# A change to a kernel

A Trainium2 kernel in Tile for eight cores. Each change is traced through the code before it is run; then its result is given, and at the end why.

## The inputs

From the reference program:

~~~python
D_MODEL = 1024
BATCH = 1
SEQ = 1024
DEPTH = 1
CHUNK = 64
Q_BLOCK = 128
HEAD_DIM = D_MODEL // 16
N_HEADS_DIFF = D_MODEL // 256
N_HEADS_SB = D_MODEL // 128
DIFF_QK_WIDTH = N_HEADS_DIFF * 2 * HEAD_DIM
DIFF_V_WIDTH = N_HEADS_DIFF * 2 * HEAD_DIM
SB_WIDTH = N_HEADS_SB * HEAD_DIM
N_BRANCHES = 2
IN_WIDTH = 2 * DIFF_QK_WIDTH + DIFF_V_WIDTH + 3 * SB_WIDTH + N_BRANCHES * D_MODEL
D_FF = ((8 * D_MODEL // 3 + 255) // 256) * 256
CONV_WIDTH = 3
N_BUCKETS = 32
MAX_DISTANCE = 128
NORM_EPS = 1e-6
kernel_name = "hybrid_diff_stickbreak_convffn_block"
_drawn_inputs = setup_float32
def setup_float32(seed: int = 0) -> dict:
    key = jax.random.key(0)
    ks = jax.random.split(key, 20)
    f32 = jnp.float32
    nrm = lambda k, shape, s: jax.random.normal(k, shape, f32) * s
    return {
        "x": nrm(ks[0], (BATCH, SEQ, D_MODEL), 1.0),
        "norm_mix_g": 1.0 + nrm(ks[1], (DEPTH, D_MODEL), 0.02),
        "w_in": nrm(ks[2], (DEPTH, D_MODEL, IN_WIDTH), D_MODEL ** -0.5),
        "diff_lambda_q1": nrm(ks[3], (DEPTH, HEAD_DIM), 0.1),
        "diff_lambda_k1": nrm(ks[4], (DEPTH, HEAD_DIM), 0.1),
        "diff_lambda_q2": nrm(ks[5], (DEPTH, HEAD_DIM), 0.1),
        "diff_lambda_k2": nrm(ks[6], (DEPTH, HEAD_DIM), 0.1),
        "diff_subln_g": 1.0 + nrm(ks[7], (DEPTH, 2 * HEAD_DIM), 0.02),
        "rel_bias": nrm(ks[8], (N_BUCKETS, N_HEADS_DIFF), 0.5),
        "w_branch_diff": nrm(ks[9], (DEPTH, DIFF_V_WIDTH, D_MODEL), DIFF_V_WIDTH ** -0.5),
        "w_branch_sb": nrm(ks[10], (DEPTH, SB_WIDTH, D_MODEL), SB_WIDTH ** -0.5),
        "w_out": nrm(ks[11], (DEPTH, D_MODEL, D_MODEL), D_MODEL ** -0.5),
        "norm_ffn_g": 1.0 + nrm(ks[12], (DEPTH, D_MODEL), 0.02),
        "w_ffn_up": nrm(ks[13], (DEPTH, D_MODEL, 2 * D_FF), D_MODEL ** -0.5),
        "ffn_conv_w": nrm(ks[14], (DEPTH, CONV_WIDTH, D_FF), CONV_WIDTH ** -0.5),
        "ffn_conv_b": nrm(ks[15], (DEPTH, D_FF), 0.02),
        "w_ffn_down": nrm(ks[16], (DEPTH, D_FF, D_MODEL), D_FF ** -0.5),
        "norm_final_g": 1.0 + nrm(ks[17], (D_MODEL,), 0.02),
    }
def setup_float32(seed=0):
    import zlib
    import numpy as np
    out = dict(_drawn_inputs(seed))
    spreads = {}
    factors = {'norm_mix_g': 2.876,
     'diff_lambda_q1': 4.769,
     'diff_lambda_k1': 3.463,
     'diff_lambda_q2': 8.0,
     'diff_subln_g': 6.245,
     'norm_ffn_g': 4.03,
     'ffn_conv_b': 5.586,
     'norm_final_g': 2.871}
    for name, (base, spread) in spreads.items():
        noise = np.random.default_rng([zlib.crc32(name.encode()), seed]).standard_normal(out[name].shape)
        drawn = base * np.exp(spread * noise) if base else spread * noise
        out[name] = __import__('jax').numpy.asarray(drawn.astype(out[name].dtype))
    for name, factor in factors.items():
        out[name] = (out[name] * factor).astype(out[name].dtype)
    return out
def setup_inputs():
    return {k: jnp.asarray(v).astype(jnp.bfloat16) for k, v in setup_float32(0).items()}
~~~

## The kernel

This version passes the check below. Parts that the changes do not touch are left out, as marked.

~~~python
import contextlib
import math
import numpy as np
import concourse.bass as bass
from concourse import mybir
from concourse.replica_groups import get_cc_xor_peer_info
BF = mybir.dt.bfloat16
F32 = mybir.dt.float32
ACT = mybir.ActivationFunctionType
ALU = mybir.AluOpType
AX = mybir.AxisListType
ET = mybir.EngineType
D = 1024
S = 1024
FF = 2816
FH = FF // 2
NT = FH // 128
EPS = 1e-6
NEG = -30000.0
GROUP = [list(range(8))]
def input_shard_spec():
    return {
        "x": (None, ("core_a", "core_b", "hbm"), None),
        "rel_bias": (None, ("core_a", "core_b")),
        "w_ffn_down": (None, "hbm", None),
    }
def _bucket(rel):
    n = abs(rel)
    v = n if n < 8 else min(8 + int(math.floor(2.0 * math.log2(n / 8.0) + 1e-9)), 15)
    return v + (16 if rel > 0 else 0)
def carve(region, off, shape, dt=BF):
    n = (2 if dt == F32 else 1) * int(np.prod(shape))
    v = region[:, off : off + n]
    if dt == F32:
        v = v.bitcast(F32)
    if len(shape) > 1:
        names = "abc"[: len(shape)]
        v = v.rearrange("p (%s) -> p %s" % (" ".join(names), " ".join(names)), **{k: d for k, d in zip(names, shape)})
    return v
def kernel(tc, ins, outs):
    nc = tc.nc
    pid = nc.partition_id()
    par = pid % 2
# ... lines 44 to 53 left out
    with contextlib.ExitStack() as es:
# ... lines 55 to 58 left out
        small = es.enter_context(tc.sbuf_pool(name="small", bufs=4))
        dram = es.enter_context(tc.tile_pool(name="dram", bufs=1, space=bass.MemoryType.DRAM))
        ps1 = es.enter_context(tc.psum_pool(name="ps1", bufs=1))
        def psA(shape=(128, 512), dt=F32):
            return ps1.tile(list(shape), dt, name="psA", tag="A", bufs=3)
        def psG(shape=(128, 512), dt=F32):
            return ps1.tile(list(shape), dt, name="psG", tag="G", bufs=1)
        def psS(shape=(128, 1024), dt=F32):
            return ps1.tile(list(shape), dt, name="psS", tag="S", bufs=2)
        RA = act.tile([128, 8192], BF, name="RA")
        RB = act.tile([128, 8192], BF, name="RB")
        wgm = wts.tile([128, 16384], BF, name="wgm")
        wbx = wts.tile([128, 16384], BF, name="wbx")
        wq = wts.tile([128, 8, 128], BF, name="wq")
        wk = wts.tile([128, 8, 128], BF, name="wk")
        wv = wts.tile([128, 8, 128], BF, name="wv")
        wa = wts.tile([128, 8, FH], BF, name="wa")
        wb = wts.tile([128, 8, FH], BF, name="wb")
# ... lines 77 to 82 left out
        xo = act.tile([128, D], BF, name="xo")
        rrow = act.tile([2, 8, 128], BF, name="rrow")
        qT = act.tile([128, S], BF, name="qT")
        kd = act.tile([128, S], BF, name="kd")
        ks = act.tile([128, S], BF, name="ks")
        V = act.tile([128, 3, 8, 64], BF, name="V")
        dV = act.tile([128, 8, 64], BF, name="dV")
        sp0 = act.tile([128, 2048], BF, name="sp0")
        tg = act.tile([128, 2048], BF, name="tg")
        RC = act.tile([128, 4096], BF, name="RC")
        asum = [carve(RC, 2048, [4, 512]), carve(RA, 0, [8, 512])]
        sp = [carve(sp0, 0, [4, 512]), carve(RA, 4096, [8, 512])]
        E = [carve(RC, 0, [4, 512]), carve(RB, 2048, [8, 512])]
        snd = act.tile([128, 8, 128], BF, name="snd")
        rcv = act.tile([128, 8, 128], BF, name="rcv")
        snds = act.tile([128, 8, 64], BF, name="snds")
        rcvs = act.tile([128, 8, 64], BF, name="rcvs")
        hown = act.tile([128, 8, 128], BF, name="hown")
        h2own = act.tile([128, 8, 132], BF, name="h2own")
        h2par = act.tile([128, 8, 132], BF, name="h2par")
        lst = act.tile([128, 8, 2], BF, name="lst")
        hx = act.tile([128, 8, 3, 2], BF, name="hx")
        hrem = act.tile([128, 8, 2], BF, name="hrem")
# ... lines 106 to 108 left out
        rpar = carve(wvf, 512, [128], F32)
        rrem = carve(wvf, 768, [2], F32)
# ... lines 111 to 114 left out
        dpsy = carve(RC, 1024, [2, 512])
        dprx = [carve(wq[:].rearrange("p a b -> p (a b)"), 512 * h, [512]) for h in range(2)]
        dpry = [carve(wk[:].rearrange("p a b -> p (a b)"), 512 * h, [512]) for h in range(2)]
        x1 = carve(RA, 4096, [D], F32)
        junk = act.tile([128, D], BF, name="junk")
        rb = carve(RA, 4096, [S], F32)
        manual = contextlib.ExitStack()
        manual.enter_context(tc.manual_schedule(engines={ET.PE, ET.Activation, ET.DVE, ET.Pool, ET.SP}))
        def wcols(off, n):
            return w_in[:, bass.ds(off, n)].rearrange("(k p) c -> p k c", p=128)
        gmr = const.tile([8, 128], BF, name="gmr")
        nc.scalar.dma_start(gmr[:], ins["norm_mix_g"][0].rearrange("(t f) -> t f", f=128))
        relb = const.tile([32, 1], BF, name="relb")
# ... lines 128 to 130 left out
        pre = const.tile([8, 1], BF, name="pre")
        nc.scalar.activation(pre[:], gmr[:, 0:1], ACT.Softplus)
        oh = const.tile([32, 384], BF, name="oh")
        bdr = dram.tile([1, 384], BF, name="bdr")
        bvec = const.tile([1, 384], BF, name="bvec")
        brev = const.tile([128, 256], BF, name="brev")
        brsrc = bass.AP(tensor=bdr[:].tensor, offset=bdr[:].offset, ap=[[1, 128], [1, 256]])
        nc.sync.dma_start(xo[:], x[:, :])
        nc.sync.dma_start(wq[:, :, 0:64], wcols(pid * 64, 64))
        nc.sync.dma_start(wq[:, :, 64:128], wcols(pid * 64 + 1536, 64))
        nc.sync.dma_start(wk[:, :, 0:64], wcols(pid * 64 + 512, 64))
        nc.sync.dma_start(wk[:, :, 64:128], wcols(pid * 64 + 2048, 64))
        coll = contextlib.ExitStack()
        cc = coll.enter_context(
            tc.collective(
                replica_groups=GROUP, alternate_barrier_sems=True, shared_outs=[hT, rrow[:], V[:, 1, :, :], rcvs[:], rcv[:]], sems=9
            )
        )
        srow, sv, sas, sad = cc.sems[5:9]
        ones = const.tile([128, 128], BF, name="ones")
        nc.vector.memset(ones[:], 1.0)
        ident = const.tile([128, 128], BF, name="ident")
        jrev = const.tile([128, 128], BF, name="jrev")
        tri = const.tile([128, 128], BF, name="tri")
        shf = const.tile([128, 128], BF, name="shf")
        shl = const.tile([128, 128], BF, name="shl")
# ... lines 157 to 166 left out
        mhalf = const.tile([128, 4], F32, name="mhalf")
        nc.vector.memset(mhalf[:], -0.5)
        epsc = const.tile([128, 1], F32, name="epsc")
        nc.vector.memset(epsc[:], EPS)
        vecs = const.tile([128, 128], BF, name="vecs")
        nc.gpsimd.memset(vecs[:], 0.0)
        warm = psG()
        for _ in range(14):
            nc.tensor.matmul(warm[:, 0:128], ones[:], ones[:], start=True, stop=True)
        gt = psA((128, 8), BF)
        nc.tensor.transpose(gt[:], gmr[:], ident[0:8, 0:8])
        gmc = const.tile([128, 8], F32, name="gmc")
        nc.vector.tensor_copy(gmc[:], gt[:])
        def rstd_from(ssq, scale, bias, width=1):
            s = small.tile([128, width], F32, name="std")
            nc.scalar.activation(s[:], ssq, ACT.Sqrt, bias=bias, scale=scale)
            r = small.tile([128, width], F32, name="rs_b")
            nc.vector.reciprocal(r[:], s[:])
            return r
        def table(func):
            nc.scalar.activation(pre[:], epsc[0:8, :], func)
        rs = const.tile([128, 8], F32, name="rs")
        pvs = {}
        def v_mm(j):
            pvs[j] = psS((128, 2, 64))
            for k in range(8):
                nc.tensor.matmul(pvs[j][:], hT[:, j, k, :], wv[:, k, :], start=k == 0, stop=k == 7)
        def v_out(j):
            nc.scalar.activation(V[:, 0:3:2, j, :], pvs.pop(j)[:], ACT.Identity, scale=rs[:, j : j + 1])
        def dv_half(h):
            j0 = 4 * h
            pd = psA((128, 4, 64))
            nc.tensor.matmul(pd[:], shf[:], V[:, 2, j0 : j0 + 4, :], start=True, stop=False)
            if j0 == 0:
                nc.tensor.matmul(pd[:, 1:4, :], shl[:], V[:, 2, 0:3, :], start=False, stop=True)
            else:
                nc.tensor.matmul(pd[:], shl[:], V[:, 2, j0 - 1 : j0 + 3, :], start=False, stop=True)
            nc.vector.tensor_copy(dV[:, j0 : j0 + 4, :], pd[:])
        def sb_z(h, i):
            nb = 4 * (h + 1)
            q0 = max(i * 128 - 512 * h, 0)
            pz = psA()
            nc.tensor.matmul(
                pz[:, q0:512], ks[:, i * 128 : (i + 1) * 128], qT[:, 512 * h + q0 : 512 * (h + 1)], start=True, stop=True
# ... lines 211 to 226 left out
        def sb_e(h, i):
            nb = 4 * (h + 1)
            q0 = max(i * 128 - 512 * h, 0)
            a0 = max((i + 1) * 128 - 512 * h, 0)
            pc = psA()
            nc.tensor.matmul(pc[:, q0:512], tri[:], sp[h][:, i, q0:512], start=True, stop=i == nb - 1)
            if i < nb - 1:
                nc.tensor.matmul(pc[:, a0:512], ones[:], asum[h][:, i, a0:512], start=False, stop=True)
            nc.scalar.activation(E[h][:, i, q0:512], pc[:, q0:512], ACT.Exp, scale=-1.0)
            if i >= 4 * h:
                blk = E[h][:, i, q0 : q0 + 128]
# ... lines 238 to 240 left out
        def sb_pv(j):
            h, c = j // 4, (j % 4) * 128
            po = psA((128, 64))
            for i in range(j, -1, -1):
                nc.tensor.matmul(po[:], E[h][:, i, c : c + 128], dV[:, i, :], start=i == j, stop=i == 0)
            nc.vector.tensor_tensor(snds[:, j, :], po[:], V[:, 2, j, :], ALU.add)
        def diff_s(j):
# ... lines 248 to 250 left out
            for c0 in range(0, n, 512):
# ... lines 252 to 256 left out
                if lo < hi:
                    off = 256 - (n - lo)
                    nc.tensor.matmul(
                        s[:, lo:hi], jrev[:], brev[:, off : off + hi - lo], start=False, stop=True, skip_group_check=True
                    )
            nm = small.tile([128, 1], F32, name="nm")
            nc.vector.tensor_reduce(nm[:], s[:, 0:n], AX.X, ALU.max, negate=True)
            return s, nm
        def diff_exp(j, s, nm):
            n = (j + 1) * 128
            p = work.tile([128, S], BF, name="p")
            rsum = small.tile([128, 1], F32, name="rsum")
            nc.scalar.activation(p[:, 0:n], s[:, 0:n], ACT.Exp, bias=nm[:], accum_out=rsum[:])
            return p, rsum
        def diff_t(j, p, rsum):
            pt = psA((128, 8, 128), BF)
            for i in range(j + 1):
                nc.tensor.transpose(pt[:, i, :], p[:, i * 128 : (i + 1) * 128], ident[:])
            pT = work.tile([128, 8, 128], BF, name="pT")
            nc.vector.tensor_copy(pT[:, 0 : j + 1, :], pt[:, 0 : j + 1, :])
            ri = small.tile([128, 1], F32, name="ri")
            nc.vector.reciprocal(ri[:], rsum[:])
            return pT, ri
        def diff_pv(j, pT, ri):
            po = psA((128, 128))
            for i in range(j + 1):
                nc.tensor.matmul(po[:], pT[:, i, :], V[:, 0:2, i, :], start=i == 0, stop=i == j)
            nc.vector.tensor_scalar(snd[:, j, :], po[:], ri[:], None, ALU.mult)
        class Gate:
            def __init__(self, c, ps=psG):
                self.c, self.ps, self.k = c, ps, 0
            def step(self, n=8):
                c = self.c
                if self.k == 0:
                    self.pg = self.ps()
                for k in range(self.k, min(self.k + n, 8)):
                    nc.tensor.matmul(self.pg[:], hown[:, k, :], wg[:, k, c * 512 : (c + 1) * 512], start=k == 0, stop=k == 7)
                self.k = min(self.k + n, 8)
            def act(self):
                assert self.k == 8
                nc.scalar.activation(tg[:, self.c * 512 : (self.c + 1) * 512], self.pg[:], ACT.Tanh, scale=rhalf[:])
        nc.gpsimd.tensor_copy(oh[:], ohf)
        pts = [psS((128, 4, 128), BF), psS((128, 4, 128), BF)]
        for k in range(8):
            nc.tensor.transpose(pts[k // 4][:, k % 4, :], xo[:, k * 128 : (k + 1) * 128], ident[:])
        def keep_warm(n):
            for _ in range(n):
                nc.tensor.matmul(warm[:], ident[:], xo[:, 0:512], start=True, stop=True)
        keep_warm(3)
        ssq = small.tile([128, 1], F32, name="ssq")
        nc.scalar.activation(junk[:], xo[:], ACT.Square, accum_out=ssq[:])
        ro = const.tile([128, 1], F32, name="ro")
        incs = []
        pieces = ((0, 1), (1, 2), (2, 4), (4, 6), (6, 8))
        for n, (k0, k1) in enumerate(pieces):
# ... lines 312 to 321 left out
            if n == 3:
                rhl = const.tile([128, 2], BF, name="rhl")
                nc.vector.tensor_copy(rhl[:, 0:1], ro[:])
                nc.vector.tensor_tensor(rhl[:, 1:2], ro[:], rhl[:, 0:1], ALU.subtract)
                prt = psA((2, 128), BF)
                nc.tensor.transpose(prt[:], rhl[:], ident[:])
                rtwo = const.tile([2, 128], BF, name="rtwo")
# ... lines 329 to 332 left out
            incs.append(
                cc.remote_dma_broadcast_einops(
                    hT[:, :, ks2, :].rearrange("p r k t -> p r (k t)"),
                    hown[:, ks2, :].rearrange("p k t -> p (k t)"),
                    remote_sem=cc.sems[n],
                    repeat="R p f -> S p R f",
                )
            )
        rhalf = const.tile([128, 1], F32, name="rhalf")
        nc.vector.tensor_scalar(rhalf[:], ro[:], 0.5, None, ALU.mult)
        bps = psA((1, 384))
        nc.tensor.matmul(bps[:], relb[:], oh[:], start=True, stop=True)
        nc.scalar.copy(bvec[:], bps[:])
        keep_warm(5)
        nc.vector.tensor_tensor(shf[:], shf[:], ident[:], ALU.subtract)
        nc.vector.memset(kd[64:128, :], 0.0)
        nc.vector.memset(ks[0:64, :], 0.0)
        def load_wg(c):
            nc.sync.dma_start(
                wg[:, :, c * 256 : (c + 1) * 256],
                w_in[:, 3072 + c * 256 : 3072 + (c + 1) * 256].rearrange("(k p) c -> p k c", p=128),
            )
        nc.sync.dma_start(bdr[:], bvec[:])
        nc.sync.dma_start(wv[:, :, 0:64], wcols(pid * 64 + 1024, 64))
        nc.sync.dma_start(wv[:, :, 64:128], wcols(pid * 64 + 2560, 64))
        nc.sync.dma_start(brev[:], brsrc)
        for c in range(8):
            load_wg(c)
        cw = ins["ffn_conv_w"][0]
        for j in range(3):
            nc.sync.dma_start(
                vecs[j * NT : (j + 1) * NT, :],
                cw[j, bass.ds(par * FH, FH)].rearrange("(t f) -> t f", f=128),
            )
        nc.sync.dma_start(
            vecs[33:44, :], ins["ffn_conv_b"][0, bass.ds(par * FH, FH)].rearrange("(t f) -> t f", f=128)
        )
        nc.sync.dma_start(vecs[52:60, :], ins["norm_ffn_g"][0].rearrange("(t f) -> t f", f=128))
        nc.sync.dma_start(vecs[60:61, :], ins["diff_subln_g"][:, :])
        lamv = const.tile([128, 4, 64], BF, name="lamv")
        for n, nm in enumerate(("diff_lambda_q1", "diff_lambda_k1", "diff_lambda_q2", "diff_lambda_k2")):
            nc.sync.dma_start(lamv[:, n, :], ins[nm][0:1, :].broadcast_to([128, 64]))
        def load_up(t0, t1):
            n = (t1 - t0) * 128
            for w, base in ((wa, 0), (wb, FF)):
                nc.sync.dma_start(
                    w[:, :, t0 * 128 : t1 * 128],
                    wup[:, bass.ds(par * FH + (base + t0 * 128), n)].rearrange("(k p) c -> p k c", p=128),
                )
        pqk = [psA(), psA(), psA(), psG()]
        def row_scale():
            cc.wait_inc(srow, incr, acquire=[rrow[:]])
            prb = psS()
            for h in range(2):
# ... lines 387 to 390 left out
            for j in range(8):
                nc.tensor.matmul(prc[:, j : j + 1], rrow[:, j, :], ones[0:2, 0:1], start=True, stop=True)
            nc.scalar.copy(rb[:, 0:512], prb[:, 0:512])
            nc.scalar.copy(rs[:], prc[:])
            nc.scalar.copy(rb[:, 512:1024], prb[:, 512:1024])
        for n, (k0, k1) in enumerate(pieces):
            cc.wait_inc(cc.sems[n], incs[n], acquire=[hT[:, :, k0:k1, :]])
            for g in range(4):
                for k in range(k0, k1):
# ... lines 400 to 404 left out
        def q_out(h):
            cs = slice(h * 512, (h + 1) * 512)
            nc.vector.scalar_tensor_tensor(qT[:, cs], pqk[2 * h][:], 0.125, rb[:, cs], ALU.mult, ALU.mult)
        def ks_out(h):
            cs = slice(h * 512, (h + 1) * 512)
            nc.vector.tensor_tensor(ks[64:128, cs], pqk[2 * h + 1][64:128, :], rb[64:128, cs], ALU.mult)
        def kd_out(h):
            cs = slice(h * 512, (h + 1) * 512)
            nc.vector.tensor_tensor(kd[0:64, cs], pqk[2 * h + 1][0:64, :], rb[0:64, cs], ALU.mult)
# ... lines 414 to 426 left out
        for j in range(6):
# ... lines 428 to 431 left out
            if j > 0:
                g0.step(2 if j > 2 else 1)
        for arm in tc.SwitchCoreId([ET.Pool], n=128):
            p = get_cc_xor_peer_info(arm.logical, 1)
# ... lines 436 to 441 left out
        for w, nm in ((wbs, "w_branch_sb"), (wbd, "w_branch_diff")):
            for k in range(0, 4, 2):
                nc.sync.dma_start(
                    w[:, k : k + 2, :], ins[nm][0, k * 128 : (k + 2) * 128, :].rearrange("(k p) c -> p k c", p=128)
                )
        for k in range(0, 8, 2):
            nc.sync.dma_start(
                wo[:, k : k + 2, :], ins["w_out"][0, k * 128 : (k + 2) * 128, :].rearrange("(k p) c -> p k c", p=128)
            )
        nc.gpsimd.memset(hrem[:], 0.0)
        nc.gpsimd.memset(rrem, 0.0)
        nc.gpsimd.memset(onesf, 1.0)
        nc.gpsimd.memset(h2own[:], 0.0)
# ... lines 455 to 457 left out
        def S_(j):
            sts[j] = diff_s(j)
        def X_(j):
            sts[j] = diff_exp(j, *sts[j])
        def T_(j):
            sts[j] = diff_t(j, *sts[j])
        def P_(j):
            diff_pv(j, *sts.pop(j))
# ... lines 466 to 477 left out
        sb_e(1, 3)
        cc.wait_inc(sv, 16, acquire=[V[:, 1, :, :]])
        T_(7)
        S_(5)
# ... lines 482 to 527 left out
        nc.vector.memset(wa[:, 0, 0:1], 0.0)
        vt = psA((128, 128), BF)
        nc.tensor.transpose(vt[:], vecs[:], ident[:])
        cols = const.tile([128, 64], F32, name="cols")
        nc.vector.tensor_copy(cols[:], vt[:, 0:64])
        nc.vector.tensor_scalar(cols[:, 60:61], cols[:, 60:61], 0.8, None, ALU.mult)
        cwcol = lambda j, t: cols[:, j * NT + t : j * NT + t + 1]
        cbcol = lambda t: cols[:, 33 + t : 34 + t]
        lp = const.tile([128, 2, 64], F32, name="lp")
        nc.vector.tensor_tensor(lp[:, 0, :], lamv[:, 0, :], lamv[:, 1, :], ALU.mult)
        nc.vector.tensor_tensor(lp[:, 1, :], lamv[:, 2, :], lamv[:, 3, :], ALU.mult)
        ls = const.tile([128, 2], F32, name="ls")
        nc.vector.tensor_reduce(ls[:], lp[:], AX.X, ALU.add)
        le = const.tile([128, 2], F32, name="le")
        nc.scalar.activation(le[:], ls[:], ACT.Exp)
        nlam = const.tile([128, 1], F32, name="nlam")
        nc.vector.tensor_tensor(nlam[:], le[:, 1:2], le[:, 0:1], ALU.subtract)
        nc.vector.tensor_scalar(nlam[:], nlam[:], -0.2, None, ALU.add)
        cc.wait_inc(sad, inc, acquire=[rcv[:]])
        cc.wait_inc(sas, incs, acquire=[rcvs[:]])
        coll.close()
        gfin = [carve(snd[:].rearrange("p a b -> p (a b)"), 0, [512]), carve(RA, 7168, [512])]
        def load_gfin(c):
            nc.sync.dma_start(
                gfin[c],
                ins["norm_final_g"][c * 512 : (c + 1) * 512].rearrange("(o d) -> o d", o=1).broadcast_to([128, 512]),
            )
        table(ACT.Sqrt)
        load_up(0, 2)
        load_gfin(0)
        load_up(2, 4)
        load_up(4, 6)
        load_up(6, 8)
        g2 = Gate(2)
        g2.step()
        g3 = Gate(3, psA)
        g3.step(4)
        yT = carve(RB, 3072, [8, 128], BF)
        pt2 = psA((128, 4, 128), BF)
        for i in range(4):
            nc.tensor.transpose(pt2[:, i, :], rcvs[:, 2 * i : 2 * i + 2, :], ident[:])
        nc.scalar.copy(yT[:, 4:8, :], pt2[:])
        g3.step()
        gat = carve(wgm, 0, [8, D], BF)
        coll = contextlib.ExitStack()
        cc = coll.enter_context(
            tc.collective(
                replica_groups=GROUP,
                alternate_barrier_sems=True,
                shared_outs=[h2par[:], hrem[:], rpar, rrem, *(b[:] for b in dprx + dpry), gat],
                sems=16,
            )
        )
        sa, sh, sd0, sd1, se0, se1, se2, sgx, sgv, sgy, sgz, sgw, sgu, sr, srh, sd2 = cc.sems
        rv = rcv[:].rearrange("p (h n) f -> p h n f", n=2)
        od = carve(RB, 0, [4, 128], F32)
        sq = carve(RB, 1024, [4, 128], F32)
        s4 = small.tile([128, 4], F32, name="s4")
        for h in (slice(0, 2), slice(2, 4)):
            for a, b in ((slice(0, 64), slice(64, 128)), (slice(64, 128), slice(0, 64))):
                nc.vector.scalar_tensor_tensor(od[:, h, a], rv[:, h, 1, b], nlam[:], rv[:, h, 0, a], ALU.mult, ALU.add)
        for i in range(2):
            nc.scalar.activation(sq[:, i, :], od[:, i, :], ACT.Square, accum_out=s4[:, i : i + 1])
        nc.vector.tensor_tensor(sq[:, 2:4, :], od[:, 2:4, :], od[:, 2:4, :], ALU.mult)
        nc.vector.tensor_reduce(s4[:, 2:4], sq[:, 2:4, :], AX.X, ALU.add)
        r4 = rstd_from(s4[:], 1.0 / 128, epsc[:], 4)
        ydn = carve(RB, 2048, [4, 128], BF)
        for h in (slice(0, 2), slice(2, 4)):
            nc.vector.tensor_tensor(ydn[:, h, :], od[:, h, :], r4[:, h].unsqueeze(2).broadcast_to([128, 2, 128]), ALU.mult)
        g2.act()
        g3.act()
        table(ACT.Sqrt)
        bst = psS()
        bs = [bst[:, 0:512], bst[:, 512:1024]]
        def branch(dst, w, c, o):
            for i in range(4):
                nc.tensor.matmul(dst[c], yT[:, o + i, :], w[:, i, c * 512 : (c + 1) * 512], start=i == 0, stop=i == 3)
        branch(bs, wbs, 0, 4)
        pt1 = psA((128, 4, 128), BF)
        for i in range(4):
            nc.tensor.transpose(pt1[:, i, :], ydn[:, i, :], ident[:])
        branch(bs, wbs, 1, 4)
        nc.vector.tensor_scalar(yT[:, 0:4, :], pt1[:], cols[:, 60:61], None, ALU.mult)
        bdt = [psA(), psA()]
        bd = [t[:] for t in bdt]
        branch(bd, wbd, 0, 0)
        branch(bd, wbd, 1, 0)
        m1 = carve(RB, 4096, [2, D], BF)
        mT = carve(RA, 6144, [8, 128], BF)
        for c in range(2):
            cs = slice(c * 512, (c + 1) * 512)
            nc.vector.scalar_tensor_tensor(m1[:, 0, cs], tg[:, 1024 + c * 512 : 1536 + c * 512], 1.0, bs[c], ALU.add, ALU.mult)
        for c in range(2):
            cs = slice(c * 512, (c + 1) * 512)
            nc.vector.scalar_tensor_tensor(m1[:, 1, cs], tg[:, cs], 1.0, bd[c], ALU.add, ALU.mult)
            pm = psA((128, 4, 128))
            for h in range(2):
                for i in range(4):
# ... lines 626 to 628 left out
                    )
            nc.scalar.copy(mT[:, 4 * c : 4 * c + 4, :], pm[:])
        ox = [psA(), psA()]
        ups = {}
        def wout(c, k0, k1):
            for k in range(k0, k1):
                nc.tensor.matmul(ox[c][:], mT[:, k, :], wo[:, k, c * 512 : (c + 1) * 512], start=k == 0, stop=k == 7)
        def up_own(t, k0=0, k1=8, half=(0, 1)):
            fs = slice(t * 128, (t + 1) * 128)
            for n in half:
                v, w = ups[t][n], (wa, wb)[n]
                for k in range(k0, k1):
                    nc.tensor.matmul(
                        v[:, 132:260], w[:, k, fs], h2own[:, k, 2:130] if t < 4 else h2on[:, k, :], start=k == 0, stop=k == 7, skip_group_check=True
                    )
        def up_tiles(t):
            if t % 2 == 0 and t < NT - 1:
                pu = psS()
                ups[t] = (pu[:, 0:260], pu[:, 512:772], pu[:, 384:512])
            else:
                ups[t] = ((psG if t % 4 == 1 else psA)()[:, 0:260], psA()[:, 0:260])
        x1b = carve(RA, 7168, [2, 512], BF)
        sx = small.tile([128, 3], F32, name="sx")
        s1 = small.tile([128, 2], F32, name="s1")
        def x1b_part(n):
            c, o, w = ((0, 0, 512), (1, 0, 256), (1, 256, 256))[n]
            nc.vector.scalar_tensor_tensor(
                x1b[:, c, o : o + w], ox[c][:, o : o + w], 0.5, xo[:, c * 512 + o : c * 512 + o + w], ALU.mult, ALU.add
            )
            nc.scalar.activation(junk[:, 0:w], x1b[:, c, o : o + w], ACT.Square, accum_out=sx[:, n : n + 1])
        def x1_full(c):
            cs = slice(c * 512, (c + 1) * 512)
            nc.vector.scalar_tensor_tensor(x1[:, cs], ox[c][:], 0.5, xo[:, cs], ALU.mult, ALU.add)
        def h2_raw(c):
            tr = psA((128, 4, 128), BF)
            for i in range(4):
                nc.tensor.transpose(tr[:, i, :], x1b[:, c, i * 128 : (i + 1) * 128], ident[:])
            nc.vector.tensor_tensor(
                h2own[:, 4 * c : 4 * c + 4, 2:130],
                tr[:],
                cols[:, 52 + 4 * c : 56 + 4 * c].unsqueeze(2).broadcast_to([128, 4, 128]),
                ALU.mult,
            )
# ... lines 672 to 692 left out
        up_own(3, 0, 4)
        nc.vector.tensor_scalar(dgf, ident[:], r1[:], None, ALU.mult)
        up_own(0, 4, 8)
        rps = ups[0][2]
        nc.tensor.matmul(rps, onesf, dgf, start=True, stop=True, skip_group_check=True)
        nc.scalar.copy(rown, rps)
        table(ACT.Gelu)
        nc.vector.tensor_copy(rall[:, 132:260], rown)
# ... lines 701 to 703 left out
        for arm in tc.SwitchCoreId([ET.Pool], n=128):
            c = arm.logical % 8
            p = get_cc_xor_peer_info(arm.logical, 1)
            cc.remote_dma(
                h2par[:], h2own[:], remote_sem=sa, pid=p.peer_pid, routing_id=p.peer_routing_id, dma_engine_mask=p.peer_dma_mask
            )
            nxt = (c + 1, c + 2) if c % 2 == 1 and c < 7 else ()
            def halo(dst, src, sem):
                for d in nxt:
                    q = get_cc_xor_peer_info(arm.logical, c ^ d)
                    m = q.peer_dma_mask
                    cc.remote_dma(
                        dst, src, remote_sem=sem, pid=q.peer_pid, routing_id=q.peer_routing_id, dma_engine_mask=m & -m
                    )
            halo(hrem[:], lst[:], sh)
            cc.remote_dma(
                rpar, rown, remote_sem=sr, pid=p.peer_pid, routing_id=p.peer_routing_id, dma_engine_mask=p.peer_dma_mask
            )
            halo(rrem, rown[:, 126:128], srh)
            cc.wait_inc(sa, 16, acquire=[h2par[:]])
            if c >= 2:
                cc.wait_inc(sh, 1, acquire=[hrem[:]])
            cc.wait_inc(sr, 16, acquire=[rpar])
            if c >= 2:
                cc.wait_inc(srh, 1, acquire=[rrem])
        def halo_pair(cat, own, rem, par_):
            nc.vector.tensor_copy(cat[0], own)
            nc.vector.tensor_copy(cat[1], rem)
            nc.vector.tensor_copy(cat[2], par_)
        halo_pair([hx[:, :, n, :] for n in range(3)], lst[:], hrem[:], h2par[:, :, 128:130])
        nc.vector.tensor_copy(h2par[:, :, 0:2], hx[:, :, bass.ds(par, 1), :].rearrange("p k o c -> p k (o c)"))
        nc.vector.tensor_copy(h2par[:, :, 130:132], hx[:, :, bass.ds(par + 1, 1), :].rearrange("p k o c -> p k (o c)"))
        h2on = carve(RA, 0, [8, 128])
        h2pn = carve(RA, 1056, [8, 132])
        nc.vector.tensor_tensor(h2on, h2own[:, :, 2:130], rown.unsqueeze(1).broadcast_to([128, 8, 128]), ALU.mult)
        nc.vector.tensor_copy(rall[:, 2:130], rpar)
        halo_pair([rx[:, n, :] for n in range(3)], rown[:, 126:128], rrem, rpar[:, 126:128])
        nc.vector.tensor_copy(rall[:, 0:2], rx[:, bass.ds(par, 1), :].rearrange("p o c -> p (o c)"))
        nc.vector.tensor_copy(rall[:, 130:132], rx[:, bass.ds(par + 1, 1), :].rearrange("p o c -> p (o c)"))
        nc.gpsimd.tensor_tensor(h2pn, h2par[:], rall[:, 0:132].unsqueeze(1).broadcast_to([128, 8, 132]), ALU.mult)
        nc.vector.memset(wa[:, 0, 1024:1025], 0.0)
        load_up(8, 11)
        for t0 in range(0, NT, 2):
            t1 = min(t0 + 2, NT)
            nc.sync.dma_start(wdn[:, t0:t1, :], wdown[t0 * 128 : t1 * 128, :].rearrange("(t p) c -> p t c", p=128))
        load_gfin(1)
        manual.close()
        gl = carve(wgm, 8192, [NT, 2, 128], BF)
        rmid = rall.rearrange("p (a b) -> p a b", a=2)[:, :, 2:130]
        def up_par(t):
            fs = slice(t * 128, (t + 1) * 128)
            va, vb = ups[t][0:2]
            for v, w in ((va, wa), (vb, wb)):
                for k in range(8):
                    nc.tensor.matmul(
                        v[:, 0:132], w[:, k, fs], (h2par[:] if t < 4 else h2pn)[:, k, :], start=k == 0, stop=k == 7, skip_group_check=True
                    )
            ua = va.rearrange("p (a b) -> p a b", a=2)
            ub = vb.rearrange("p (a b) -> p a b", a=2)[:, :, 2:130]
            if t < 4:
                uf = carve(RB, 1024 + 520 * (t % 2), [260], F32)
                nc.vector.tensor_tensor(uf, va, rall, ALU.mult)
                ua = uf.rearrange("p (a b) -> p a b", a=2)
                uc = carve(RB, 2064 + 512 * (t % 2), [2, 128], F32)
                nc.vector.tensor_tensor(uc, ub, rmid, ALU.mult)
                ub = uc
            cv = carve(RB, 512 * (t % 2), [2, 128], F32)
            nc.scalar.activation(cv, ua[:, :, 2:130], ACT.Identity, bias=cbcol(t), scale=cwcol(2, t))
            nc.vector.scalar_tensor_tensor(cv, ua[:, :, 1:129], cwcol(1, t), cv, ALU.mult, ALU.add)
            nc.vector.scalar_tensor_tensor(cv, ua[:, :, 0:128], cwcol(0, t), cv, ALU.mult, ALU.add)
            g1 = carve(RB, 3088 + 256 * (t % 2), [2, 128], BF)
            nc.scalar.activation(g1, cv, ACT.Gelu)
            nc.vector.tensor_tensor(gl[:, t, :, :], g1, ub, ALU.mult)
        def up_next(t):
            up_tiles(t)
            up_own(t)
        for t in range(3):
            up_par(t)
        for t in range(4, NT):
            up_next(t)
            up_par(t - 1)
        up_par(NT - 1)
        tail = contextlib.ExitStack()
        tail.enter_context(tc.manual_schedule(engines={ET.PE, ET.Activation, ET.DVE, ET.Pool, ET.SP}))
        dx0, xa, xb = psS((128, 512)), psS((128, 256)), psA((128, 256))
        dy = [psA()]
        def down(dst, o, w, slot, ts=range(NT)):
            for t in ts:
                nc.tensor.matmul(
                    dst,
                    gl[:, t, bass.ds(slot, 1), :].rearrange("p o f -> p (o f)"),
                    wdn[:, t, o : o + w],
                    start=t == 0,
                    stop=t == NT - 1,
                )
        waf = wa[:].rearrange("p a b -> p (a b)")
        yx = carve(RB, 5120, [D], F32)
        finx = carve(RB, 7168, [D], BF)
        yy = carve(wgm, 11008, [D], F32)
        fin = carve(RB, 4096, [D], BF)
        hs = [slice(0, 512), slice(512, 1024)]
        def add_x(o, w, d):
            nc.vector.tensor_tensor(yx[:, o : o + w], d[:], x1[:, o : o + w], ALU.add)
        class Norm:
            def __init__(self, y, got, off):
                self.y, self.got = y, got
                self.yg = carve(waf, off, [D], F32)
                self.sy = small.tile([128, 3], F32, name="sy")
                self.s2 = small.tile([128, 3], F32, name="s2")
            def part(self, n):
                c, o, w = ((0, 0, 512), (1, 0, 256), (1, 256, 256))[n]
                v = self.y[:, c * 512 + o : c * 512 + o + w]
                nc.vector.tensor_tensor(v, v, self.got[c][:, o : o + w], ALU.add)
                self.square(n)
            def square(self, n):
                o, w = ((0, 512), (512, 256), (768, 256))[n]
                nc.scalar.activation(junk[:, o : o + w], self.y[:, o : o + w], ACT.Square, accum_out=self.sy[:, n : n + 1])
            def weight(self, o, w):
                g = gfin[o // 512][:, o % 512 : o % 512 + w]
                nc.vector.tensor_tensor(self.yg[:, o : o + w], self.y[:, o : o + w], g, ALU.mult)
            def total(self, n):
                s2, sy = self.s2, self.sy
                if n == 0:
                    nc.vector.tensor_scalar(s2[:, 0:1], sy[:, 0:1], 1.0 / D, EPS, ALU.mult, ALU.add)
                else:
                    nc.vector.scalar_tensor_tensor(
                        s2[:, n : n + 1], sy[:, n : n + 1], 1.0 / D, s2[:, n - 1 : n], ALU.mult, ALU.add
                    )
            def rstd_start(self):
                self.std = small.tile([128, 1], F32, name="stdn")
                nc.scalar.activation(self.std[:], self.sy[:, 2:3], ACT.Sqrt, bias=self.s2[:, 1:2], scale=1.0 / D)
            def rstd_end(self):
                self.r = small.tile([128, 1], F32, name="rn")
                nc.vector.reciprocal(self.r[:], self.std[:])
            def scale(self, f):
                for v in (slice(0, 512), slice(512, 640)):
                    nc.vector.tensor_scalar(f[:, v], self.yg[:, v], self.r[:], None, ALU.mult)
                v = slice(640, 1024)
                nc.scalar.activation(f[:, v], self.yg[:, v], ACT.Identity, scale=self.r[:])
        def send(arm, x, dst, src, sem):
            p = get_cc_xor_peer_info(arm.logical, x)
            cc.remote_dma(dst, src, remote_sem=sem, pid=p.peer_pid, routing_id=p.peer_routing_id, dma_engine_mask=p.peer_dma_mask)
        def rank0_total(arm, ranks):
            return sum(get_cc_xor_peer_info(arm.logical + r, r).peer_dma_mask.bit_count() for r in ranks)
        down(dx0[:], 0, 512, par)
        nc.scalar.copy(dpsx[:, 0, :], dx0[:])
        table(ACT.Sqrt)
        add_x(0, 512, dx0)
        down(xa[:], 512, 256, par)
        nc.scalar.copy(dpsx[:, 1, 0:256], xa[:])
        add_x(512, 256, xa)
        down(xb[:], 768, 256, par)
        nc.scalar.copy(dpsx[:, 1, 256:512], xb[:])
        add_x(768, 256, xb)
        for arm in tc.SwitchCoreId([ET.Pool], n=128):
            for dst, src, sem in (
                (dprx[0], dpsx[:, 0, :], sd0),
                (dprx[1][:, 0:256], dpsx[:, 1, 0:256], sd1),
                (dprx[1][:, 256:512], dpsx[:, 1, 256:512], sd2),
            ):
                if arm.logical % 2 == 0:
                    send(arm, 1, dst, src, sem)
                else:
                    cc.wait_inc(sem, 16, acquire=[dst])
        nx = Norm(yx, dprx, 0)
        nx.part(0)
        nx.total(0)
        nx.weight(0, 512)
        nx.part(1)
        nx.part(2)
        nx.total(1)
        nx.rstd_start()
        nx.weight(512, 512)
        nx.rstd_end()
        ya, yb = psG((128, 256)), psA((128, 256))
        down(dy[0][:], 0, 512, 1 - par)
        nc.scalar.copy(dpsy[:, 0, :], dy[0][:])
        for arm in tc.SwitchCoreId([ET.Pool], n=128):
            if arm.logical % 2 == 1:
                send(arm, 1, dpry[0][:], dpsy[:, 0, :], se0)
            else:
                cc.wait_inc(se0, 16, acquire=[dpry[0][:]])
        down(ya[:], 512, 256, 1 - par)
        nx.scale(finx)
        nc.scalar.copy(dpsy[:, 1, 0:256], ya[:])
        down(yb[:], 768, 256, 1 - par, range(0, 5))
        nc.tensor.matmul(dy[0][:], ident[:], dpry[0][:], start=False, stop=True, skip_group_check=True)
        down(yb[:], 768, 256, 1 - par, range(5, NT))
        nc.scalar.copy(dpsy[:, 1, 256:512], yb[:])
        ny = Norm(yy, dpry, 2048)
        for arm in tc.SwitchCoreId([ET.Pool], n=128):
            c = arm.logical % 8
            if c % 2 == 1:
                send(arm, c, gat[:, c, :], finx, sgx if c < 4 else sgv)
                send(arm, 1, dpry[1][:, 0:256], dpsy[:, 1, 0:256], se1)
                send(arm, 1, dpry[1][:, 256:512], dpsy[:, 1, 256:512], se2)
            else:
                cc.wait_inc(se1, 16, acquire=[dpry[1][:, 0:256]])
                if c == 0:
                    cc.wait_inc(sgx, rank0_total(arm, (1, 3)), acquire=[gat[:, 0:4, :]])
                cc.wait_inc(se2, 16, acquire=[dpry[1][:, 256:512]])
            if c == 0:
                cc.wait_inc(sgv, rank0_total(arm, (5, 7)), acquire=[gat[:, 4:8, :]])
        nc.tensor.matmul(ya[:], ident[:], dpry[1][:, 0:256], start=False, stop=True, skip_group_check=True)
        for k in range(1, 8, 2):
            nc.sync.dma_start(out[k * 128 : (k + 1) * 128, :], gat[:, k, :])
        nc.vector.tensor_tensor(yy[:, 0:512], dy[0][:], x1[:, 0:512], ALU.add)
        ny.square(0)
        ny.weight(0, 512)
        nc.vector.tensor_tensor(yy[:, 512:768], ya[:], x1[:, 512:768], ALU.add)
        ny.square(1)
        nc.vector.tensor_tensor(yy[:, 768:1024], yb[:], x1[:, 768:1024], ALU.add)
        ny.total(0)
        ny.weight(512, 256)
        ny.part(2)
        ny.total(1)
        ny.weight(768, 256)
        ny.rstd_start()
        ny.rstd_end()
        ny.scale(fin)
        nc.sync.dma_start(out[0:128, :], fin)
        for arm in tc.SwitchCoreId([ET.Pool], n=128):
            c = arm.logical % 8
            if c in (2, 4, 6):
                send(arm, c, gat[:, c, hs[0]], fin[:, hs[0]], sgy if c == 2 else sgz)
                send(arm, c, gat[:, c, hs[1]], fin[:, hs[1]], sgu if c == 2 else sgw)
            if c == 0:
                cc.wait_inc(sgy, rank0_total(arm, (2,)), acquire=[gat[:, 2, hs[0]]])
                cc.wait_inc(sgu, rank0_total(arm, (2,)), acquire=[gat[:, 2, hs[1]]])
                cc.wait_inc(sgz, rank0_total(arm, (4, 6)), acquire=[gat[:, 4:8, hs[0]]])
                cc.wait_inc(sgw, rank0_total(arm, (4, 6)), acquire=[gat[:, 4:8, hs[1]]])
        for k, h, e in ((2, 0, nc.sync), (2, 1, nc.scalar), (4, 0, nc.sync), (6, 0, nc.scalar), (4, 1, nc.sync), (6, 1, nc.scalar)):
            e.dma_start(out[k * 128 : (k + 1) * 128, hs[h]], gat[:, k, hs[h]])
        tail.close()
        coll.close()
~~~

## The check

Each version is built for the chip and then run in the instruction-level simulator with its race detector on. The run must end, and the outputs must be finite and agree with the reference within bounds. A version can fail by a data race, a semaphore race, a deadlock, NaN or inf, wrong values, a read of memory that it has not written, or a refusal by the build. The simulator fills memory that was never written with NaN and refuses most reads of bytes that still belong to an earlier tile. Tile gives a tile its slot at its first write; tiles of one tag take their slots in the order in which the code first writes them, while other ready work may be reordered; a deadlock over slots is found when the kernel is built.

## Change 1, to the kernel above

~~~diff
--- before.py
+++ after.py
@@ -569,16 +569,17 @@
         nc.scalar.copy(yT[:, 4:8, :], pt2[:])
         g3.step()
         gat = carve(wgm, 0, [8, D], BF)
+        gy = carve(wgm, 13056, [3, D + 2], BF)
         coll = contextlib.ExitStack()
         cc = coll.enter_context(
             tc.collective(
                 replica_groups=GROUP,
                 alternate_barrier_sems=True,
-                shared_outs=[h2par[:], hrem[:], rpar, rrem, *(b[:] for b in dprx + dpry), gat],
-                sems=16,
+                shared_outs=[h2par[:], hrem[:], rpar, rrem, *(b[:] for b in dprx + dpry), gat, gy],
+                sems=15,
             )
         )
-        sa, sh, sd0, sd1, se0, se1, se2, sgx, sgv, sgy, sgz, sgw, sgu, sr, srh, sd2 = cc.sems
+        sa, sh, sd0, sd1, se0, se1, se2, sgx, sgv, sgy, sgz, sgw, sr, srh, sd2 = cc.sems
         rv = rcv[:].rearrange("p (h n) f -> p h n f", n=2)
         od = carve(RB, 0, [4, 128], F32)
         sq = carve(RB, 1024, [4, 128], F32)
@@ -805,9 +806,8 @@
         def add_x(o, w, d):
             nc.vector.tensor_tensor(yx[:, o : o + w], d[:], x1[:, o : o + w], ALU.add)
         class Norm:
-            def __init__(self, y, got, off):
-                self.y, self.got = y, got
-                self.yg = carve(waf, off, [D], F32)
+            def __init__(self, y, got, yg, r):
+                self.y, self.got, self.yg, self.r = y, got, yg, r
                 self.sy = small.tile([128, 3], F32, name="sy")
                 self.s2 = small.tile([128, 3], F32, name="s2")
             def part(self, n):
@@ -833,13 +833,13 @@
                 self.std = small.tile([128, 1], F32, name="stdn")
                 nc.scalar.activation(self.std[:], self.sy[:, 2:3], ACT.Sqrt, bias=self.s2[:, 1:2], scale=1.0 / D)
             def rstd_end(self):
-                self.r = small.tile([128, 1], F32, name="rn")
                 nc.vector.reciprocal(self.r[:], self.std[:])
-            def scale(self, f):
+            @staticmethod
+            def scale(f, src, r):
                 for v in (slice(0, 512), slice(512, 640)):
-                    nc.vector.tensor_scalar(f[:, v], self.yg[:, v], self.r[:], None, ALU.mult)
+                    nc.vector.tensor_scalar(f[:, v], src[:, v], r[:], None, ALU.mult)
                 v = slice(640, 1024)
-                nc.scalar.activation(f[:, v], self.yg[:, v], ACT.Identity, scale=self.r[:])
+                nc.scalar.activation(f[:, v], src[:, v], ACT.Identity, scale=r[:])
         def send(arm, x, dst, src, sem):
             p = get_cc_xor_peer_info(arm.logical, x)
             cc.remote_dma(dst, src, remote_sem=sem, pid=p.peer_pid, routing_id=p.peer_routing_id, dma_engine_mask=p.peer_dma_mask)
@@ -865,17 +865,11 @@
                     send(arm, 1, dst, src, sem)
                 else:
                     cc.wait_inc(sem, 16, acquire=[dst])
-        nx = Norm(yx, dprx, 0)
+        ya, yb = psG((128, 256)), psA((128, 256))
+        nx = Norm(yx, dprx, carve(waf, 0, [D], F32), small.tile([128, 1], F32, name="rn"))
         nx.part(0)
         nx.total(0)
         nx.weight(0, 512)
-        nx.part(1)
-        nx.part(2)
-        nx.total(1)
-        nx.rstd_start()
-        nx.weight(512, 512)
-        nx.rstd_end()
-        ya, yb = psG((128, 256)), psA((128, 256))
         down(dy[0][:], 0, 512, 1 - par)
         nc.scalar.copy(dpsy[:, 0, :], dy[0][:])
         for arm in tc.SwitchCoreId([ET.Pool], n=128):
@@ -883,20 +877,29 @@
                 send(arm, 1, dpry[0][:], dpsy[:, 0, :], se0)
             else:
                 cc.wait_inc(se0, 16, acquire=[dpry[0][:]])
+        nx.part(1)
+        nx.part(2)
+        nx.total(1)
+        nx.rstd_start()
+        nx.weight(512, 512)
+        nx.rstd_end()
         down(ya[:], 512, 256, 1 - par)
-        nx.scale(finx)
         nc.scalar.copy(dpsy[:, 1, 0:256], ya[:])
-        down(yb[:], 768, 256, 1 - par, range(0, 5))
+        nx.scale(finx, nx.yg, nx.r)
+        down(yb[:], 768, 256, 1 - par)
+        nc.scalar.copy(dpsy[:, 1, 256:512], yb[:])
         nc.tensor.matmul(dy[0][:], ident[:], dpry[0][:], start=False, stop=True, skip_group_check=True)
-        down(yb[:], 768, 256, 1 - par, range(5, NT))
-        nc.scalar.copy(dpsy[:, 1, 256:512], yb[:])
-        ny = Norm(yy, dpry, 2048)
+        yb16 = carve(RB, 0, [D + 2], BF)
+        ny = Norm(yy, dpry, yb16, yb16[:, D : D + 2].bitcast(F32))
         for arm in tc.SwitchCoreId([ET.Pool], n=128):
             c = arm.logical % 8
             if c % 2 == 1:
-                send(arm, c, gat[:, c, :], finx, sgx if c < 4 else sgv)
+                if c < 4:
+                    send(arm, c, gat[:, c, :], finx, sgx)
                 send(arm, 1, dpry[1][:, 0:256], dpsy[:, 1, 0:256], se1)
                 send(arm, 1, dpry[1][:, 256:512], dpsy[:, 1, 256:512], se2)
+                if c > 4:
+                    send(arm, c, gat[:, c, :], finx, sgv)
             else:
                 cc.wait_inc(se1, 16, acquire=[dpry[1][:, 0:256]])
                 if c == 0:
@@ -920,19 +923,21 @@
         ny.weight(768, 256)
         ny.rstd_start()
         ny.rstd_end()
-        ny.scale(fin)
-        nc.sync.dma_start(out[0:128, :], fin)
         for arm in tc.SwitchCoreId([ET.Pool], n=128):
             c = arm.logical % 8
-            if c in (2, 4, 6):
-                send(arm, c, gat[:, c, hs[0]], fin[:, hs[0]], sgy if c == 2 else sgz)
-                send(arm, c, gat[:, c, hs[1]], fin[:, hs[1]], sgu if c == 2 else sgw)
+            sem = {2: sgy, 4: sgz, 6: sgw}.get(c)
+            if sem is not None:
+                i = c // 2 - 1
+                send(arm, c, gy[:, i, 0:768], yb16[:, 0:768], sem)
+                send(arm, c, gy[:, i, 768:].bitcast(F32), yb16[:, 768:].bitcast(F32), sem)
             if c == 0:
-                cc.wait_inc(sgy, rank0_total(arm, (2,)), acquire=[gat[:, 2, hs[0]]])
-                cc.wait_inc(sgu, rank0_total(arm, (2,)), acquire=[gat[:, 2, hs[1]]])
-                cc.wait_inc(sgz, rank0_total(arm, (4, 6)), acquire=[gat[:, 4:8, hs[0]]])
-                cc.wait_inc(sgw, rank0_total(arm, (4, 6)), acquire=[gat[:, 4:8, hs[1]]])
-        for k, h, e in ((2, 0, nc.sync), (2, 1, nc.scalar), (4, 0, nc.sync), (6, 0, nc.scalar), (4, 1, nc.sync), (6, 1, nc.scalar)):
-            e.dma_start(out[k * 128 : (k + 1) * 128, hs[h]], gat[:, k, hs[h]])
+                for r, sem in ((2, sgy), (4, sgz), (6, sgw)):
+                    cc.wait_inc(sem, 2 * rank0_total(arm, (r,)), acquire=[gy[:, r // 2 - 1, :]])
+        ny.scale(fin, yb16, ny.r)
+        nc.sync.dma_start(out[0:128, :], fin)
+        for k in (2, 4, 6):
+            g = gy[:, k // 2 - 1, :]
+            Norm.scale(gat[:, k, :], g, g[:, D : D + 2].bitcast(F32))
+            nc.sync.dma_start(out[k * 128 : (k + 1) * 128, :], gat[:, k, :])
         tail.close()
         coll.close()
~~~

### Trace

**Step 1. The diff, hunk by hunk.**
- `gy = carve(wgm, 13056, [3, D + 2], BF)` is new and joins `shared_outs`. `sems` goes from 16 to 15, and `sgu` leaves the unpacking.
- `Norm.__init__` takes `yg` and `r` from outside. `rstd_end` no longer makes the tile "rn". `scale` becomes a static method with `f, src, r`.
- `ya, yb` (tags G and A) are created earlier. `nx.part(1)` through `nx.rstd_end()` move below the `se0` switch.
- `nx.scale` moves after the copy into `dpsy[:, 1, 0:256]`. The `yb` product is no longer split, and the `dpry[0]` matmul follows it.
- `yb16 = carve(RB, 0, [D + 2], BF)` becomes the weighted row of `ny`, with its reciprocal in the last two columns.
- On cores 5 and 7 the `finx` send follows the two `dpsy` sends.
- At the end, cores 2, 4 and 6 send unscaled rows and the factor into `gy`. The scaling of `gat[:, 2/4/6, :]` is done on the receiver, and whole rows go out on the sync queue.

**Step 2. Extents in `wgm`.** `gat` takes 0..8192. `gl` takes 8192 + 11·2·128 = 11008. `yy` takes 2048 bf16 places from 11008 to 13056. `gy` needs 3·1026 = 3078, so 13056..16134, below 16384. No live carve printed overlaps it. The gate weights lay there earlier: `load_wg` fills 8·256 columns for 8 k, which is 16384 places. The definition of `wg` is left out, but its size and the reuse by `gat` point to `wgm`. The last gate read, `g3.step()`, is written before the new collective opens, and remote writes come at the very end.

**Step 3. Extents in `RB`.** `yb16` covers 0..1026. `cv` used 0..1024 and `uf` starts at 1024, both in `up_par`. Their last reads produce `gl`, which every `down` reads before `yy` exists. `fin` is 4096..5120, `yx` 5120..7168 and `finx` 7168..8192. Is `dpsx` in the way? Its line is left out; its data would be a product already sent, and Tile tracks the local overwrite in any case.

**Step 4. Alignment and views.** The factor in `yb16` sits at place 1024, byte 2048. In `gy[i]` it sits at place 13056 + 1026i + 1024: bytes 28160, 30212 and 32264, each a multiple of 4. The slice `gy[:, i, 768:]` has 258 bf16 places, so 129 fp32; it starts at byte 2(13824 + 1026i), again a multiple of 4. The source starts at byte 1536. The Trainium skill's SBUF page requires a start at a multiple of the element size, which holds for all. The scalar operand has shape [128, 1] in fp32, legal on VectorE and as a ScalarE scale.

**Step 5. Semaphores.** The names are sa, sh, sd0, sd1, se0, se1, se2, sgx, sgv, sgy, sgz, sgw, sr, srh, sd2: fifteen, matching `sems=15`. Core 2 sends twice to `sgy`, core 4 to `sgz`, core 6 to `sgw`. The former code waited `rank0_total(arm, (2,))` for one send, so one send raises the mask's bit count. Two sends raise twice that, and the wait is `2 * rank0_total(arm, (r,))`. Can a partial mix of the two sends meet it? No: the wait equals the sum of all increments, so it passes only when both have ended. The semaphores have one sender each and one wait.

**Step 6. What the sends carry.** Bytes 0..768 of `yb16` in columns come from `ny.weight(0, 512)` and `ny.weight(512, 256)`. Columns 768..1024 come from `ny.weight(768, 256)`, and 1024..1026 from `ny.rstd_end()`. All are written above the switch, under views of the same `RB`, so Tile orders the sends after them. The later `ny.scale(fin, yb16, ny.r)` only reads `yb16`, alongside DMA reads.

**Step 7. The receiver.** On core 0 the acquires name `gy[:, 0, :]`, `gy[:, 1, :]` and `gy[:, 2, :]` before `Norm.scale` reads them. The target rows of `gat` have no remote writer any more: odd rows are the only remote ones, and `sgx`/`sgv` acquires cover 0:4 and 4:8 earlier in the code. The odd rows' output DMAs read other bytes than the even rows being written.

**Step 8. Other cores.** All cores execute the last loop, but only core 0 receives. Elsewhere `gy` holds old gate weights, written bytes of the same tile `wgm`. Does the fp32 view of two bf16 weights give NaN? The upper half is a finite bf16 value, so the number is finite, and its product with a weight is finite. `nx` on even cores likewise computes on `dprx` places that no peer fills, which are carved from `wq`. Those cores' `out` rows from 128 on were not meaningful before either, since they were copied from unfilled `gat` rows.

**Step 9. Moved `nx` work.** The ScalarE order is now square 0, copy `dpsy` 0, squares 1 and 2, sqrt, copy `ya`, scale, copy `yb`. On odd cores squares 1 and 2 need `sd1`, `sd2`, which even cores send in the first Pool switch, before any wait of theirs. Even cores then wait `se0`, needing the odd core's `dy` and its copy, now placed before squares 1 and 2, and, for square 0 ahead of that copy, `sd0`, which even cores send in the same first switch. No cycle forms. `nx.r` is written by `rstd_end` before `scale` reads it, and `finx` is written before its sends.

**Step 10. Pool order.** Core 1 sends `finx`, then `se1`, `se2`; core 5 sends `se1`, `se2`, then `finx`. Core 0 waits `se1`, `sgx`, `se2`, `sgv`; core 4 waits `se1` and `se2`. Every wait has a sender that itself waits on no later step of the receiver.

**Step 11. PSUM.** Tag A is first written by `xb`, then `dy[0]`, then `yb`, within three slots; creating `yb` earlier keeps that order. Tag G gives `ya` its own bank. `down(yb[:], ...)` now starts at t = 0 and stops at 10 in one run. `dy[0]` gets the identity matmul with `start=False` later, yet its bank was cleared and set only by its own first product, so by the skill's PSUM rule it adds. Its copy into `dpsy` precedes that in the code, and Tile orders the pair.

**Step 12. Arithmetic.** For `ny`, y·g is rounded to bf16 before the multiplication by r, then rounded again. The extra relative error is about 2^-9 per element, no larger than the output rounding. The sums of squares use fp32 `yy`, untouched. `part(2)` still adds `dpry[1][:, 256:512]` once. `staticmethod` calls with three arguments match in all three places, and no name `sgu` is left.

**Step 13. Weighing.** No fault was followed to a failure. The riskiest new access is the read of `gy` with its embedded factor. On core 0 the line `cc.wait_inc(sem, 2 * rank0_total(arm, (r,)), acquire=[gy[:, r // 2 - 1, :]])` closes it; on the others, earlier weight loads leave finite bytes. Remaining doubt lies in the unprinted carves and in the added rounding. The forecast is that it passes.

Verdict before the run: it passes the check (chance of passing: 83 in 100).

### Result

The version passed the check.

## Why change 1 passed

A near version produced NaN or inf:

~~~text
concourse.bass_interp.WorkerFailure: Worker process crashed during simulation: 7 (exit code 1)
Worker 7 raised bass_rust.NonfiniteError: RB_122 has 2 nan elements, 0.006056201550387597%
~~~

From that version to this one:

~~~diff
--- before.py
+++ after.py
@@ -930,5 +930,5 @@
                 i = c // 2 - 1
                 send(arm, c, gy[:, i, 0:768], yb16[:, 0:768], sem)
-                send(arm, c, gy[:, i, 768:], yb16[:, 768:], sem)
+                send(arm, c, gy[:, i, 768:].bitcast(F32), yb16[:, 768:].bitcast(F32), sem)
             if c == 0:
                 for r, sem in ((2, sgy), (4, sgz), (6, sgw)):
~~~

The last two columns of `yb16` hold no bf16 values: `yb16[:, D : D + 2].bitcast(F32)` is where `nc.vector.reciprocal(self.r[:], self.std[:])` puts the fp32 factor. Read as bf16, the upper half of a finite fp32 is finite, but the lower half is sixteen arbitrary mantissa bits, which spell a NaN when bits 7 to 14 are all ones and bits 0 to 6 are not all zero.

The near version sent `yb16[:, 768:]` as bf16. Its message fits that operand: 2 NaN out of 128 × 258 = 33024 elements is 0.0060562 %, and `RB` is the region under `yb16`. The two elements are most likely low halves of the factor on two partitions; the message names neither the column nor the instruction, and no printed line ties its worker 7 to a sending core.

The passing line sends `yb16[:, 768:].bitcast(F32)`. Each of its 129 elements is then a pair of finite bf16 products, whose fp32 value is finite, or the factor itself. The receiver also splits the types: `Norm.scale` reads columns 0 to 1024 as bf16 and `g[:, D : D + 2].bitcast(F32)` as fp32. The deciding rule comes from the message and this diff: the simulator refuses a `remote_dma` source that holds NaN under the operand's dtype. That a DMA of equal dtypes would move the same bytes on a chip is likely, not run.

The trace in hindsight. Step 4 came nearest: it checked `gy[:, i, 768:]` as 129 fp32 elements, but only for alignment. No step asked what the factor's halves are as bf16, the risk that the cast removes. Step 8 put the NaN question to the opposite view only, two weights read as fp32.

Step 10 is false in "Core 0 waits `se1`, `sgx`, `se2`, `sgv`" as a Pool order: `cc.wait_inc` runs nothing there, and this core's later accesses to the buffers in `acquire=` wait. Step 9 makes the same slip in "Even cores then wait `se0`": their Pool does not stop there, and later accesses to `dpry[0]` wait.

Step 3 left `dpsx` to an unprinted line, and step 2 inferred that `wg` lies in `wgm`. The pass shows that neither these carves nor the rounding doubted in step 13 fails the check; it does not show where `dpsx` and `wg` lie.

To carry over. When a change packs an fp32 scalar into a bf16 buffer, check the dtype under which each DMA and compute operand covers those bytes: the simulator tests values under that dtype, and the low half of an fp32 can be a bf16 NaN.
